# A change to a kernel

A Trainium2 kernel in raw Bass. Each change is traced through the code before it is run; then its result is given, and at the end why.

## The inputs

From the reference program:

~~~python
D_MODEL = 2048
BATCH = 1
SEQ = 256
DEPTH = 1
HEAD_DIM = 128
NSA_HEADS = 8
NSA_KV_HEADS = 2
CMP_LEN = 32
CMP_STRIDE = 16
CMP_HIDDEN = 2 * HEAD_DIM
SEL_BLOCK = 64
SEL_TOP_N = 16
NSA_WINDOW = 512
NSA_Q_CHUNK = 64
SWA_HEADS = 8
SWA_KV_HEADS = 2
SWA_WINDOW = 128
MOBA_HEADS = 8
MOBA_KV_HEADS = 2
MOBA_BLOCK = 256
MOBA_TOP_K = 3
MOBA_Q_CHUNK = 16
BAND_BLOCK = 128
N_BUCKETS = 32
BUCKET_MAX_DIST = 128
TOTAL_HEADS = NSA_HEADS + SWA_HEADS + MOBA_HEADS
N_BRANCHES = 3
MIX_WIDTH = NSA_HEADS * HEAD_DIM
D_FF = 4 * D_MODEL
RMS_EPS = 1e-6
NEG_INF = -1e30
FORCE_SCORE = 1e30
TINY = 1e-30
SPLIT_POINTS = tuple(int(v) for v in np.cumsum(SPLIT_SIZES)[:-1])
D_IN = sum(SPLIT_SIZES)
DEPTH_2 = 2
CHUNK = 64
Q_BLOCK = 128
NORM_EPS = 1e-6
A_HEADS = 8
A_HEAD_DIM = 128
IDX_HEADS = 16
IDX_DIM = 64
TOPK_MAX = 256
POOL_WINDOWS = (2, 4, 8, 16)
POOL_GROUP = 256
POOL_WIDTH = POOL_GROUP * len(POOL_WINDOWS)
C_HEADS = 8
Q_LORA = 512
KV_LORA = 256
QK_NOPE = 128
QK_ROPE = 64
def setup_inputs(seed=0):
    out = dict(first_inputs(seed))
    for name, value in second_inputs(seed + 1).items():
        if name != "x":
            out[name + "_2"] = value
    return out
def setup_inputs(seed=0):
    import zlib
    import numpy as np
    out = dict(_drawn_inputs(seed))
    spreads = {}
    factors = {'swa_sinks': 4.01,
     'norm_mix': 3.519,
     'q_norm_g_2': 8.0,
     'kv_norm_g_2': 4.335,
     'lru_ba_2': 200.0,
     'lru_bx_2': 153.408,
     'lru_conv_b_2': 64.0,
     'lru_wa_2': 35.768,
     'lru_lambda_2': 26.432,
     'lru_conv_w_2': 8.0,
     'lru_wx_2': 8.0}
    for name, (base, spread) in spreads.items():
        noise = np.random.default_rng([zlib.crc32(name.encode()), seed]).standard_normal(out[name].shape)
        drawn = base * np.exp(spread * noise) if base else spread * noise
        out[name] = jnp.asarray(drawn.astype(out[name].dtype))
    for name, factor in factors.items():
        out[name] = (out[name] * factor).astype(out[name].dtype)
    return out
~~~

## The kernel

This version passes the check below. Parts that the changes do not touch are left out, as marked.

~~~python
from contextlib import ExitStack
import numpy as np
import concourse.bass as bass
from concourse import mybir
F32 = mybir.dt.float32
F32R = mybir.dt.float32r
I32 = mybir.dt.int32
ALU = mybir.AluOpType
ACT = mybir.ActivationFunctionType
AX = mybir.AxisListType.X
P = 128
TOK = 256
D = 2048
KT = D // P
EPS = 1e-6
# ... lines 16 to 18 left out
RING = 8
SPLIT = 4
CHUNK = 1024
A_TAIL = 268
AB_TAIL = 368
BW = 512
NCH = 8
# ... lines 26 to 28 left out
HD = 128
A_COLS = 2560
GATE_COLS = 24
BC_COLS = 1536
# ... lines 33 to 70 left out
    k1, k0 = np.arange(256)[None, :], np.arange(128)[None, :]
# ... lines 72 to 85 left out
def build_program(nc, d):
    with ExitStack() as ctx:
        def sb(name, shape, dt=F32):
            return ctx.enter_context(nc.sbuf_tensor(name, shape, dt))
        def sem(name):
            return ctx.enter_context(nc.semaphore(name))
        xres = sb("xres", [P, 2, D])
# ... lines 93 to 96 left out
        lh = (sb("l_hi", [P, KT, TOK], F32R), sb("l_lo", [P, KT, TOK], F32R))
        mh = (sb("m_hi", [P, KT, TOK], F32R), sb("m_lo", [P, KT, TOK], F32R))
# ... lines 99 to 101 left out
        w_lo = sb("w_lo", [P, RING, CHUNK], F32R)
        w_hi = sb("w_hi", [P, RING, CHUNK], F32R)
        ident = sb("ident_sb", [P, P])
        pk = sb("pk_sb", [P, PACK_N])
        st = sb("stats", [P, 128])
# ... lines 107 to 110 left out
        late = sb("late", [P, 4096])
        main = sb("main", [P, 11136])
        ps = ctx.enter_context(nc.psum_tensor("ps", [P, 8, 512], F32))
# ... lines 114 to 123 left out
        hi_done, lo_done, chunk_used = sem("hi_done"), sem("lo_done"), sem("chunk_used")
        acc_free = sem("acc_free")
        rows_ready = sem("rows_ready")
        tp_done, thi_done, lhs_ready = sem("tp_done"), sem("thi_done"), sem("lhs_ready")
        cleared = sem("cleared")
        thi_half, lhs_half = sem("thi_half"), sem("lhs_half")
        x_in = [sem(f"x_in{i}") for i in range(4)]
        head_in, small_in, tb_in, scr_st, gain_in = sem("head_in"), sem("small_in"), sem("tb_in"), sem("scr_st"), sem("gain_in")
        setup_pe, setup_dve = sem("setup_pe"), sem("setup_dve")
        cw_ready, cmp_gelu, cmp_pe, cmp_done = sem("cw_ready"), sem("cmp_gelu"), sem("cmp_pe"), sem("cmp_done")
# ... lines 134 to 142 stand in the diff
        conv_a, conv_m, hid_hi, hid_ready = [sem(n) for n in ("conv_a", "conv_m", "hid_hi", "hid_ready")]
        aux_in, lru_v, lru_a, lru_p, rope_v, rope_a = [sem(n) for n in ("aux_in", "lru_v", "lru_a", "lru_p", "rope_v", "rope_a")]
        ST = {n: st[:, 2 * i:2 * i + 2] for i, n in enumerate(
            ("mean", "root", "rstd", "mean2", "root2", "rstd2", "rstd12", "rq", "rkv", "tmp0", "tmp1", "tmp2"))}
        ssp = st[:, 24:32].rearrange("p (a b) -> p a b", a=2)
        ssp2 = st[:, 32:40].rearrange("p (a b) -> p a b", a=2)
# ... lines 149 to 156 left out
        def acc(par, w=BW):
            return ps[:, 2 * par:2 * par + 2, 0:w]
# ... lines 159 to 196 left out
        def wait(eng, s, v):
            if not isinstance(v, int) or v > 0:
                eng.wait_ge(s, v)
# ... lines 200 to 203 left out
        def load_block(sp, q, w, row0, col, width=BW, nch=NCH, k0=0, kt=2):
# ... lines 205 to 210 left out
        def split_hi(act, q, ks):
            for k in ks:
                n = width(q, k)
                wait(act, raw_in[k % RING], 16 * (q + k // RING + 1))
                if n == 0:
                    act.wait_ge(hi_done, 8 * q + k)
                    act.sem_inc(hi_done, 1)
                    continue
                nc.scalar.activation(w_hi[:, k % RING, 0:n], raw[:, k % RING, 0:n], ACT.Copy).then_inc(hi_done, 1)
        def split_lo(dve, q, ks):
            for k in ks:
                n = width(q, k)
                dve.wait_ge(hi_done, 8 * q + k + 1)
                if n == 0:
                    dve.wait_ge(lo_done, 8 * q + k)
                    dve.sem_inc(lo_done, 1)
                    continue
                nc.vector.tensor_tensor(w_lo[:, k % RING, 0:n], raw[:, k % RING, 0:n], w_hi[:, k % RING, 0:n].bitcast(F32),
                                        ALU.subtract).then_inc(lo_done, 1)
        def mm_chunk(pe, q, k, lhs, kts, out, first, last, w=BW):
            pe.wait_ge(lo_done, 8 * q + k + 1)
            hi = w_hi[:, k % RING, 0:len(kts) * w].rearrange("p (a b) -> p a b", b=w)
            lo = w_lo[:, k % RING, 0:len(kts) * w].rearrange("p (a b) -> p a b", b=w)
            for j, kt in enumerate(kts):
                for tt in range(2):
                    xh = lhs[0][:, kt, tt * P:(tt + 1) * P]
                    xl = lhs[1][:, kt, tt * P:(tt + 1) * P]
                    o = out[:, tt, :]
                    nc.tensor.matmul(o, xh, hi[:, j, :], start=first and j == 0, stop=False)
# ... lines 240 to 245 stand in the diff
                turns(0)
            wait(pe, acc_free, u - 1)
# ... lines 248 to 262 left out
        def turn(pe, t, rows, ready, n=4):
            pe.wait_ge(*ready)
            wait(pe, lhs_ready, t)
            for j in range(n):
                for tt in range(2):
                    m = nc.tensor.transpose(tp4[:, j, tt * P:(tt + 1) * P], rows[:, tt, j * P:(j + 1) * P], ident[:])
            m.then_inc(tp_done, 1)
        def turn_hi(act, t, dst, gain=None, n=4):
            act.wait_ge(tp_done, t + 1)
            if gain is None:
                i = nc.scalar.activation(dst[0], tp4, ACT.Copy)
            else:
                for j in range(n):
                    i = nc.scalar.activation(dst[0][:, j, :], tp4[:, j, :], ACT.Copy, scale=gain[:, j:j + 1])
                    if j == 1 and n == 4:
                        i.then_inc(thi_half, 1)
            i.then_inc(thi_done, 1)
        def turn_lo(dve, t, dst, gain=None, n=4):
            if gain is None or n < 4:
                dve.wait_ge(thi_done, t + 1)
            if gain is None:
                i = nc.vector.tensor_tensor(dst[1], tp4, dst[0].bitcast(F32), ALU.subtract)
            else:
                for j in range(n):
                    if n == 4 and j == 0:
                        dve.wait_ge(thi_half, HALVES.index(t) + 1)
                    if n == 4 and j == 2:
                        dve.wait_ge(thi_done, t + 1)
                    i = nc.vector.scalar_tensor_tensor(dst[1][:, j, :], tp4[:, j, :], gain[:, j:j + 1],
                                                       dst[0][:, j, :].bitcast(F32), ALU.mult, ALU.subtract)
                    if n == 4 and j == 1:
                        i.then_inc(lhs_half, 1)
            i.then_inc(lhs_ready, 1)
        def tiles(lhs, kt):
            return (lhs[0][:, kt:kt + 4, :], lhs[1][:, kt:kt + 4, :])
        def gains(name, layer=0):
            a = PACK[name] + 16 * layer
            return pk[:, a:a + 16]
# ... lines 301 to 333 left out
        def pe_attend(pe, us, n0, e0, g0, T, between=None):
# ... lines 335 to 381 left out
        def act_attend(act, us, n0, e0, g0, T, between=None):
# ... lines 383 to 411 left out
        def dve_attend(dve, us, n0, g0, T, chain, between=None):
# ... lines 413 to 473 left out
        parts_d = [view(main, a, 2, BW) for a in (3072, 8272, 9296)]
# ... lines 475 to 483 left out
        macc = view(main, 0, 2, D)
        hid2 = view(main, 4096, 2, BW)
        cg, cv = view(main, 5120, 4, TOK), view(main, 6144, 4, TOK)
        fcw, fcb = view(main, 7168, 3, 64), main[:, 7360:7424]
        gpost_ffn = main[:, 7424:7424 + D]
        gpost_mix = late[:, 0:D]
        zc = view(main, 0, 2, CD_X)
        zx, zy = view(main, 1664, 2, 1024), view(main, 3712, 2, 1024)
        rr, ii = view(main, 1664, 8, TOK), view(main, 3712, 8, TOK)
        xin, xc = view(main, 5760, 8, 3 + TOK), view(main, 7832, 8, TOK)
        mul = view(main, 5760, 8, TOK)
        decay_a, gy = view(late, 0, 8, TOK), view(late, 2048, 8, TOK)
        zq, zkv = m_rows[:, :, 0:1536], l_rows[:, :, 1536:3584]
        parts_m = [macc[:, :, BW * b:BW * (b + 1)] for b in (1, 2, 3)]
# ... lines 498 to 506 left out
        T_CMP, T_MIX, T_O, T_MLP = 4, 5, 9, 13
# ... lines 508 to 511 left out
        E_B = turned_by(ua, len(ua) - 1)
        E_C, E_D, E_L = E_B + 8, E_B + 16, E_B + 24
        G_B, G_C, G_END = 8, 16, 24
        N_SMALL = 13
        O2, O4, O6 = 2, 4, 6
# ... lines 517 to 523 stand in the diff
                   [zab[:, tt, 2048 + HD * h:2048 + HD * (h + 1)] for tt in range(2)], sel_mask, (mh[0][:, h, :], mh[1][:, h, :]),
                   TD["qk"][h % 2][:, 0:TOK], TD["qk"][h % 2][:, TOK:2 * TOK])
              for h in range(HEADS)]
        um = [Unit([zq[:, tt, 192 * h:192 * h + HD] for tt in range(2)], [zkv[:, tt, 256 * h:256 * h + HD] for tt in range(2)],
                   [zkv[:, tt, 256 * h + HD:256 * h + 2 * HD] for tt in range(2)], cmask2, (mh[0][:, h, :], mh[1][:, h, :]),
# ... lines 529 to 536 stand in the diff
        AB_BLOCKS += [(BW * j, BW) for j in range(6)]
        AB_POOL = 5
        CD_BLOCKS = ((832, 512), (1344, 512), (1856, 512), (2368, 512), (0, 512), (512, 320))
        CD_LRU = 4
# ... lines 541 to 555 left out
        AMID_A, AMID_B, AMID_C = (4, 1, 32), (36, 1, 48), (4, 2, 24)
        OUT_ORDER = [(b, 1) for b in (1, 2, 3)] + [(0, 1), (0, 0)] + [(b, 0) for b in (1, 2, 3)]
        OUT_PARTS, OUT_ENDS = 12, (20, 24, 28, 32)
# ... lines 559 to 565 left out
        def _(sp):
# ... lines 567 to 637 left out
            for c in range(6):
                load_chunk(sp, Q_UP, O4 + c, d["w_q_up"][:, 256 * c:256 * (c + 1)].rearrange("(k p) n -> p k n", p=P))
            for c in range(4):
# ... lines 641 to 650 stand in the diff
            nc.gpsimd.memset(rel4, 0.0).then_inc(cleared, 1)
# ... lines 652 to 692 left out
            pool.wait_ge(gain_in, 16)
            for b in range(4):
                pool.wait_ge(squares_done, 16 + 4 * b + 2)
                o = xres[:, :, BW * b:BW * (b + 1)]
                g = gwide[:, BW * b:BW * (b + 1)].unsqueeze(1).to_broadcast([P, 2, BW])
# ... lines 698 to 704 stand in the diff
                    nc.gpsimd.tensor_tensor(o, o, g, ALU.mult).then_inc(merged, 1)
            def load_mixer_end(layer):
                pool.wait_ge(at_o, G_L if layer == 0 else G_ALL)
                pool.wait_ge(at_pv, N_L if layer == 0 else N_ALL)
                pool.dma_start(gpost_mix, d["mix_post"][layer:layer + 1, :].to_broadcast([P, D])).then_inc(gain_in, 16)
# ... lines 710 to 735 left out
        def _(pe):
# ... lines 737 to 902 left out
            for b, (c, w) in enumerate(AB_BLOCKS):
# ... lines 904 to 918 left out
                mm_block(pe, Q_AB + b, U_AB + b, b % 2, lh, w=w, k0=0 if b < AB_POOL else O2,
                         need=(lhs_ready, T_X1) if b == 0 else None, each=each)
            pe.wait_ge(ix_r, IDX_HEADS)
            pe.wait_ge(acc_free, U_AB + 11)
            def out_chunks(q, o, u, c0, c1):
                for c in range(c0, c1):
                    n = c // 4 if c < OUT_ENDS[0] - 4 else c // 4 - 1
                    first = c % 4 == 0 and c != OUT_ENDS[0] - 4
                    last = c % 4 == 3 and c != OUT_ENDS[0] - 5
                    if first and n != 3:
                        pe.wait_ge(acc_free, u + n if n < 3 else u + n - 1)
                    kt = 8 * OUT_ORDER[c // 4][1] + 2 * (c % 4)
                    mm_chunk(pe, q, o + c, mh, (kt, kt + 1), acc(n % 2 if n > 2 else 0), first, last)
            def mixer_out(q, o, u, other, us, n, e, g):
                pe.wait_ge(*other)
                pe_attend(pe, us, n, e, g, TD, lambda i: out_chunks(q, o, u, amid(AMID_OUT, i - 1), amid(AMID_OUT, i)))
                pe.wait_ge(at_qk, e + HEADS)
                out_chunks(q, o, u, OUT_PARTS, OUT_ENDS[0] - 4)
# ... lines 937 to 955 stand in the diff
                        pair(j)
# ... lines 957 to 966 stand in the diff
                    pe.wait_ge(squares_done, 64)
# ... lines 968 to 979 left out
            for b, (c, w) in enumerate(CD_BLOCKS):
                def each(c, b=b):
# ... lines 982 to 988 left out
                    if (b, c) == (5, 3):
# ... lines 990 to 997 stand in the diff
                u = U_UP + c // 2
# ... lines 999 to 1005 left out
            turn(pe, T_QR + 1, qrow.rearrange("p t h c -> p t (h c)"), (rope_v, 3))
            pe.wait_ge(lhs_ready, T_QR + 2)
# ... lines 1008 to 1014 stand in the diff
            def squares(rows, col, sums):
                for tt in range(2):
                    wait(act, squares_done, aseq[0] - 1)
# ... lines 1018 to 1023 stand in the diff
            def scaled(b, u, used, dst, scale, par, w=BW, func=ACT.Copy):
                act.wait_ge(chunk_used, used)
# ... lines 1026 to 1132 left out
                        turn_hi(act, t + 4 + b, tiles(lh, 4 * b), gains("mix_pre")[:, 4 * b:4 * b + 4])
# ... lines 1134 to 1162 left out
            for b, (c, w) in enumerate(AB_BLOCKS):
# ... lines 1164 to 1177 left out
                if b < 10:
                    for x in range(2):
                        if b == AB_POOL + 1:
                            index_step(6 + x)
# ... lines 1182 to 1207 stand in the diff
                        for val in range(2):
                            b = 12 * g + 2 * j + val
# ... lines 1210 to 1215 stand in the diff
                                act.wait_ge(lhs_ready, tn)
# ... lines 1217 to 1227 left out
                            if val:
                                n = (cn + 1) // 2
                                act.wait_ge(conv_ready, n)
# ... lines 1231 to 1246 stand in the diff
                for j in range(4):
# ... lines 1248 to 1266 left out
            for b, (c, w) in enumerate(CD_BLOCKS):
# ... lines 1268 to 1272 left out
                for x in range(2 if b == 0 else 0, 6):
# ... lines 1274 to 1281 left out
                    if b == CD_LRU + 1 and x == 5:
                        act.wait_ge(rope_v, 1)
                        nc.scalar.activation(sinv, ang, ACT.Sin)
                        nc.scalar.activation(half, ang, ACT.Sin, scale=0.5).then_inc(rope_a, 1)
# ... lines 1286 to 1288 left out
                    if x == 2 and b == 5:
# ... lines 1290 to 1307 stand in the diff
                scaled(0, 0, 8 * Q_UP + O4 + n, lambda tt: z[:, tt, c:c + BW], ST["rq"] if j < 3 else ST["rkv"], (U_UP + j) % 2)
            act.wait_ge(lru_v, 3)
            nc.scalar.activation(mh[0][:, 8:16, :], xc, ACT.Copy).then_inc(lru_a, 1)
            act.wait_ge(tp_done, T_QR + 1)
# ... lines 1312 to 1320 stand in the diff
            def chain(i):
                seq[0] += 1
                i.then_inc(dve_seq, 1)
                dve.wait_ge(dve_seq, seq[0])
            def mean_square(n, out, sums, width=D):
                dve.wait_ge(squares_done, n)
                chain(nc.vector.tensor_reduce(out, sums, AX, ALU.add))
                nc.vector.tensor_scalar(out, out, 1.0 / width, EPS, ALU.mult, ALU.add).then_inc(stat_v, 1)
            def inverse(k, out, rt):
                dve.wait_ge(stat_a, k + 1)
                nc.vector.reciprocal(out, rt).then_inc(stat_v, 1)
# ... lines 1332 to 1456 left out
                        turn_lo(dve, t + 4 + b, tiles(lh, 4 * b), gains("mix_pre")[:, 4 * b:4 * b + 4])
# ... lines 1458 to 1463 left out
            chain(nc.vector.tensor_reduce(ST["tmp0"], ssp2, AX, ALU.add))
            dve.wait_ge(stat_v, 6)
            chain(nc.vector.tensor_tensor(ST["tmp1"], ST["rstd"], ST["rstd"], ALU.mult))
            chain(nc.vector.tensor_tensor(ST["tmp0"], ST["tmp0"], ST["tmp1"], ALU.mult))
# ... lines 1468 to 1474 left out
                nc.vector.tensor_scalar(xres[:, tt, :], xres[:, tt, :], ST["rstd"][:, tt:tt + 1], None, ALU.mult)
# ... lines 1476 to 1566 left out
            def store_m(used, u, par, b, add):
# ... lines 1568 to 1570 left out
                if add:
                    i = nc.vector.tensor_tensor(o, acc(par), o, ALU.add)
# ... lines 1573 to 1598 stand in the diff
                    if i > 0 and done % 4 == 0 and done > amid(AMID_OUT, i - 2):
                        dve.wait_ge(chunk_used, 8 * q + o + done)
                        nc.vector.tensor_copy(parts[done // 4 - 1], acc(0)).then_inc(acc_free, 1)
                    split_lo(dve, q, range(o + (SPLIT if i == 0 else split_to(AMID_OUT, i - 1)), o + split_to(AMID_OUT, i)))
# ... lines 1603 to 1611 stand in the diff
                    if b == 0:
# ... lines 1613 to 1619 stand in the diff
                        for val in range(2):
                            b = 12 * g + 2 * j + val
# ... lines 1622 to 1640 left out
                            if val:
                                dve.wait_ge(hid_hi, n)
                                nc.vector.tensor_tensor(mh[1][:, 4 * j:4 * j + 4, :], cg, mh[0][:, 4 * j:4 * j + 4, :].bitcast(F32),
# ... lines 1644 to 1658 stand in the diff
            def conv(g, c):
# ... lines 1660 to 1681 left out
            for b in range(6):
# ... lines 1683 to 1685 left out
                for x in range(2 if b == 0 else 0, 8 if b < 5 else 6):
# ... lines 1687 to 1699 left out
                    if b == 5 and x == 4:
                        nc.vector.scalar_tensor_tensor(mul, mul, 1.0, rr, ALU.add, ALU.mult).then_inc(lru_v, 1)
            turn_lo(dve, T_CQ + 1, tiles(mh, 12), pk[:, PACK["kv_norm"]:PACK["kv_norm"] + 2], n=2)
# ... lines 1703 to 1709 stand in the diff
            dve.wait_ge(lru_a, 7)
# ... lines 1711 to 1746 left out
            nc.vector.tensor_tensor(mh[1][:, 8:16, :], xc, mh[0][:, 8:16, :].bitcast(F32), ALU.subtract).then_inc(lru_v, 1)
            for n in range(2):
# ... lines 1749 to 1761 stand in the diff
        return np.ascontiguousarray(v.reshape(-1, P).T)
# ... lines 1763 to 1800 left out
~~~

## The check

Each version is built for the chip and then run in the instruction-level simulator with its race detector on. The run must end, and the outputs must be finite and agree with the reference within bounds. A version can fail by a data race, a semaphore race, a deadlock, NaN or inf, wrong values, a read of memory that it has not written, or a refusal by the build. The simulator fills memory that was never written with NaN and refuses most reads of bytes that still belong to an earlier tile. The race detector takes semaphore waits and drains, with what follows from them, as order. Queue order serves between TensorE's matmuls and transposes, except in the row-tile case below; on another engine it does not order a compute instruction's write after an earlier compute instruction's read, whatever the distance. It also counts as data races, when nothing orders them, two engines on one PSUM bank and 32-partition quadrant, reads included; two matmuls from different row tiles of one tiling mode into one bank and quadrant; and two Pool instructions in which different Q7 cores both read or both write the same 16 partitions, the cores being counted from each operand's start partition. A wait on an engine's compute instruction covers its earlier compute instructions. Most reads of SBUF or PSUM bytes last written under another tensor's name are refused, padding included.

## Change 1, to the kernel above

~~~diff
--- before.py
+++ after.py
@@ -134,9 +134,11 @@
         merged = sem("merged")
         dve_seq, squares_done, pool_seq = sem("dve_seq"), sem("squares_done"), sem("pool_seq")
         stat_v, stat_a = sem("stat_v"), sem("stat_a")
+        tt_done, half_out, x_rows, xt_pe, xt_hi, xt_lo, norm_v = [sem(n) for n in (
+            "tt_done", "half_out", "x_rows", "xt_pe", "xt_hi", "xt_lo", "norm_v")]
         at_t, at_qk, at_s, at_l, at_mx, at_e, at_r, at_p = [sem("at_" + n) for n in ("t", "qk", "s", "l", "mx", "e", "r", "p")]
         at_pt, at_ptc, at_pv, at_pvg, at_ohi, at_o = [sem("at_" + n) for n in ("pt", "ptc", "pv", "pvg", "ohi", "o")]
-        out_st, out_ready = sem("out_st"), sem("out_ready")
+        out_st = sem("out_st")
         pool_pe, pool_dve, pool_act, lru_pe, conv_ready = [sem(n) for n in ("pool_pe", "pool_dve", "pool_act", "lru_pe", "conv_ready")]
         sp_v, sp_a = sem("sp_v"), sem("sp_a")
         ix_rows, ix_t, ix_q, ix_s, ix_r, ix_d = [sem("ix_" + n) for n in ("rows", "t", "q", "s", "r", "d")]
@@ -240,6 +242,18 @@
                     nc.tensor.matmul(o, xh, lo[:, j, :], start=False, stop=False)
                     m = nc.tensor.matmul(o, xl, hi[:, j, :], start=False, stop=last and j == len(kts) - 1)
             m.then_inc(chunk_used, 1)
+        def mm_half(pe, q, k, lhs, kts, out, tt, first, last, w=BW):
+            pe.wait_ge(lo_done, 8 * q + k + 1)
+            hi = w_hi[:, k % RING, 0:len(kts) * w].rearrange("p (a b) -> p a b", b=w)
+            lo = w_lo[:, k % RING, 0:len(kts) * w].rearrange("p (a b) -> p a b", b=w)
+            o = out[:, tt, :]
+            for j, kt in enumerate(kts):
+                xh = lhs[0][:, kt, tt * P:(tt + 1) * P]
+                xl = lhs[1][:, kt, tt * P:(tt + 1) * P]
+                nc.tensor.matmul(o, xh, hi[:, j, :], start=first and j == 0, stop=False)
+                nc.tensor.matmul(o, xh, lo[:, j, :], start=False, stop=False)
+                m = nc.tensor.matmul(o, xl, hi[:, j, :], start=False, stop=last and j == len(kts) - 1)
+            return m
         def mm_block(pe, q, u, par, lhs, k0=0, nch=NCH, kt0=0, w=BW, hook=None, need=None, turns=None,
                      hook_at=1, each=None, turn_at=1):
             if turns is not None:
@@ -517,7 +531,7 @@
         UP_CHUNKS = (2, 4, 6, 7, 8, 9, 10)
         Q_AB, Q_ABO, Q_F0, Q_CD, Q_UP, Q_CDO, Q_F1 = 68, 79, 83, 107, 113, 114, 118
         U_AB, U_ABO, U_F0, U_CD, U_UP, U_CDO, U_F1 = 72, 83, 90, 114, 120, 127, 134
-        T_X1, T_PU, T_ABX, T_F0, T_FX, T_CD, T_CQ, T_QR, T_CDX, T_F1 = 29, 33, 35, 39, 55, 59, 63, 65, 67, 71
+        T_X1, T_PU, T_F0, T_CD, T_CQ, T_QR, T_F1 = 29, 33, 35, 51, 55, 57, 59
         def conv_tiles(g, j, val):
             return (FF2 * val + D * g + BW * j) // P
         ud = [Unit([zab[:, tt, HD * h:HD * (h + 1)] for tt in range(2)], [zab[:, tt, 1024 + HD * h:1024 + HD * (h + 1)] for tt in range(2)],
@@ -529,8 +543,10 @@
                    TD["qk"][h % 2][:, 0:TOK], TD["qk"][h % 2][:, TOK:2 * TOK], scale=SM_MLA,
                    rope=(qrT[ROPE * (h % 2):ROPE * (h % 2 + 1), h // 2, :], krT[ROPE * (h % 2):ROPE * (h % 2 + 1), :]))
               for h in range(HEADS)]
-        HALVES = [t + b for t in (0, T_O, T_X1, T_ABX, T_FX) for b in range(4)] + [T_CQ] + [T_CDX + b for b in range(4)]
-        X_ROWS = {T_ABX: 16, T_FX: 20, T_CDX: 24}
+        HALVES = [t + b for t in (0, T_O, T_X1) for b in range(4)] + [T_CQ]
+        X_TURNS = [(0, 0), (1, 0), (0, 1), (1, 1), (2, 0), (2, 1), (3, 0), (3, 1)]
+        SQ_POST, SQ_NEXT = (32, 48, 68, 84), (40, 56, 76)
+        GAINS_IN = (4, 5, 8, 9)
         N_D, N_L, N_ALL = N_END, N_END + 8, N_END + 16
         G_D, G_L, G_ALL = G_END, G_END + 8, G_END + 16
         AB_BLOCKS = [(AB_KI + AB_TAIL * j, AB_TAIL) for j in range(3)] + [(AB_QI + BW * j, BW) for j in range(2)]
@@ -641,10 +657,11 @@
                 load_chunk(sp, Q_UP, O4 + 6 + c, d["w_kv_up"][:, BW * c:BW * (c + 1)].rearrange("(k p) n -> p k n", p=P))
             load_out(Q_CDO, O6, d["cd_w_out"])
             load_ffn(Q_F1, O6, 1)
-            for b in range(4):
-                sp.wait_ge(out_ready, b + 1)
-                sp.dma_start(d["out"][:, BW * b:BW * (b + 1)].rearrange("(t p) n -> p t n", p=P),
-                             xres[:, :, BW * b:BW * (b + 1)]).then_inc(out_st, 16)
+            for tt in range(2):
+                for h in range(2):
+                    sp.wait_ge(x_rows, 24 + 4 * tt + 2 * h + 2)
+                    sp.dma_start(d["out"][P * tt:P * (tt + 1), 2 * BW * h:2 * BW * (h + 1)],
+                                 xres[:, tt, 2 * BW * h:2 * BW * (h + 1)]).then_inc(out_st, 16)
             sp.wait_ge(out_st, 64)
         @block.gpsimd
         def _(pool):
@@ -698,7 +715,7 @@
                 nc.gpsimd.tensor_tensor(o, o, g, ALU.mult).then_inc(merged, 1)
             def scaled_out(squares0, gwide, gains_in):
                 pool.wait_ge(*gains_in)
-                for b in range(4):
+                for b in range(3):
                     pool.wait_ge(squares_done, squares0 + 2 * b + 2)
                     o = macc[:, :, BW * b:BW * (b + 1)]
                     g = gwide[:, BW * b:BW * (b + 1)].unsqueeze(1).to_broadcast([P, 2, BW])
@@ -937,19 +954,56 @@
                 pe.wait_ge(at_l, n + HEADS)
                 pe.wait_ge(at_ptc, n + HEADS)
                 pe.wait_ge(at_o, g + HEADS)
-                out_chunks(q, o, u, OUT_ENDS[0] - 4, OUT_ENDS[3])
-            def new_x(x_t):
-                return lambda b: turn(pe, x_t + b, xres[:, :, BW * b:BW * (b + 1)], (rows_ready, X_ROWS[x_t] + b + 1))
-            def ffn(q, o, u, t, x_t, h):
+                out_chunks(q, o, u, OUT_ENDS[0] - 4, OUT_ENDS[2])
+                pe.wait_ge(acc_free, u + 5)
+            def turn_half(s, i):
+                b, tt = X_TURNS[i]
+                pe.wait_ge(x_rows, 8 * s + i + 1)
+                if i > 1:
+                    pe.wait_ge(xt_lo, 16 * s + 2 * (i - 1))
+                for j in range(4):
+                    a = BW * b + P * j
+                    m = nc.tensor.transpose(ps[:, 4 + i % 2, P * j:P * (j + 1)], xres[:, tt, a:a + P], ident[:])
+                m.then_inc(xt_pe, 1)
+            def last_chunks(s, q, k, kt0, out, first):
+                for i in range(4):
+                    kt = kt0 + 2 * i
+                    m = mm_half(pe, q, k + i, mh, (kt, kt + 1), out, 0, first and i == 0, i == 3)
+                m.then_inc(tt_done, 1)
+                for i in range(4):
+                    kt = kt0 + 2 * i
+                    m = mm_half(pe, q, k + i, mh, (kt, kt + 1), out, 1, first and i == 0, i == 3)
+                    m.then_inc(chunk_used, 1)
+                    if s < 3 and i > 1:
+                        turn_half(s, i - 2)
+            def first_block(s, q, k, out):
+                def turned(c, tt):
+                    pe.wait_ge(xt_lo, 16 * s + 2 * X_TURNS.index((c // 2, tt)) + c % 2 + 1)
+                for c in range(4):
+                    turned(c, 0)
+                    mm_half(pe, q, k + c, lh, (2 * c, 2 * c + 1), out, 0, c == 0, False)
+                    if c > 1:
+                        turn_half(s, c)
+                for c in range(4):
+                    turned(c, 1)
+                    m = mm_half(pe, q, k + c, lh, (2 * c, 2 * c + 1), out, 1, c == 0, False)
+                    m.then_inc(chunk_used, 1)
+                    turn_half(s, 4 + c)
+                for c in range(4, NCH):
+                    turned(c, 1)
+                    mm_chunk(pe, q, k + c, lh, (2 * c, 2 * c + 1), out, False, c == NCH - 1)
+            def ffn(s, q, o, u, t, h):
                 for g in range(2):
                     def pair(j, first=False):
                         def before():
                             turn(pe, t + 8 * g + 2 * j - 1, hid2, (acc_free, u + 12 * g + 2 * j))
                         def mine():
                             turn(pe, t + 8 * g + 2 * j, hid2, (acc_free, u + 12 * g + 2 * j + 1))
-                        mm_block(pe, q + 12 * g + 2 * j, u + 12 * g + 2 * j, 0 if u % 2 == 0 else 1, lh, k0=o,
-                                 need=(lhs_ready, x_t) if first and g == 0 else None, hook=None if first else before,
-                                 turns=new_x(x_t) if first and g == 0 else None)
+                        par = 0 if u % 2 == 0 else 1
+                        if first and g == 0:
+                            first_block(s, q, o, acc(par))
+                        else:
+                            mm_block(pe, q + 12 * g + 2 * j, u + 12 * g + 2 * j, par, lh, k0=o, hook=None if first else before)
                         mm_block(pe, q + 12 * g + 2 * j + 1, u + 12 * g + 2 * j + 1, 1 if u % 2 == 0 else 0, lh, k0=o, hook=mine)
                     pair(0, first=True)
                     with pe.Fori(1, 4) as j:
@@ -957,10 +1011,17 @@
                     for b in range(4):
                         def last():
                             turn(pe, t + 8 * g + 7, hid2, (acc_free, u + 12 * g + 8))
+                        if g == 1 and b == 3:
+                            pe.wait_ge(acc_free, u + 22)
+                            for c in range(4):
+                                mm_chunk(pe, q + 23, o + c, mh, (2 * c, 2 * c + 1), acc((u + 3) % 2), c == 0, False)
+                            last_chunks(s + 1, q + 23, o + 4, 8, acc((u + 3) % 2), False)
+                            continue
                         mm_block(pe, q + 12 * g + 8 + b, u + 12 * g + 8 + b, (u + b) % 2, mh, k0=o,
                                  need=(hid_ready, h + 4 * g) if b == 0 else None, hook=last if b == 0 else None)
             mixer_out(Q_ABO, O2, U_ABO, (pool_dve, 6), ud, N_D, E_D, G_D)
-            ffn(Q_F0, O2, U_F0, T_F0, T_ABX, 0)
+            last_chunks(0, Q_ABO, O2 + OUT_ENDS[2], 0, acc(0), True)
+            ffn(0, Q_F0, O2, U_F0, T_F0, 0)
             def lru_round(n):
                 if n == 0:
                     pe.wait_ge(lo_done, 8 * (Q_CD + CD_LRU) + O2 + 2)
@@ -990,8 +1051,10 @@
                         turn(pe, T_CQ, zc[:, :, 0:BW], (acc_free, U_CD + 5))
                 if b == CD_LRU:
                     lru_round(0)
-                mm_block(pe, Q_CD + b, U_CD + b, (U_CD + b) % 2, lh, k0=O2 if b < CD_LRU else O4, w=w,
-                         need=(lhs_ready, T_FX) if b == 0 else None, turns=new_x(T_FX) if b == 0 else None, each=each)
+                if b == 0:
+                    first_block(1, Q_CD, O2, acc(U_CD % 2))
+                    continue
+                mm_block(pe, Q_CD + b, U_CD + b, (U_CD + b) % 2, lh, k0=O2 if b < CD_LRU else O4, w=w, each=each)
             turn(pe, T_CQ + 1, zc[:, :, BW:BW + 256], (acc_free, U_CD + 6), n=2)
             pe.wait_ge(lhs_ready, T_CQ + 2)
             for c in range(6):
@@ -1008,7 +1071,8 @@
             pe.wait_ge(acc_free, U_UP + 7)
             pe.wait_ge(squares_done, 68)
             mixer_out(Q_CDO, O6, U_CDO, (lru_v, 4), um, N_L, E_L, G_L)
-            ffn(Q_F1, O6, U_F1, T_F1, T_CDX, 8)
+            last_chunks(2, Q_CDO, O6 + OUT_ENDS[2], 0, acc(0), True)
+            ffn(2, Q_F1, O6, U_F1, T_F1, 8)
         @block.scalar
         def _(act):
             aseq = [0]
@@ -1018,6 +1082,14 @@
                     aseq[0] += 1
                     i = nc.scalar.activation(ps[:, 6 + tt, 0:rows.shape[2]], rows[:, tt, :], ACT.Square,
                                              accum_out=sums[:, tt, col:col + 1]).then_inc(squares_done, 1)
+            def square(row, total):
+                wait(act, squares_done, aseq[0] - 1)
+                aseq[0] += 1
+                nc.scalar.activation(ps[:, 6 + aseq[0] % 2, 0:BW], row, ACT.Square, scale=float(D) ** -0.5,
+                                     accum_out=total).then_inc(squares_done, 1)
+            def squares_m(b):
+                for tt in range(2):
+                    square(macc[:, tt, BW * b:BW * (b + 1)], ssp[:, tt, b:b + 1])
             def root(k, out, mean):
                 act.wait_ge(stat_v, 2 * k + 1)
                 nc.scalar.activation(out, mean, ACT.Sqrt).then_inc(stat_a, 1)
@@ -1182,26 +1254,50 @@
                         split_hi(act, q, (o + 12 + x,))
                 if b == 3:
                     pool_in(0)
-            def mixer_out(q, o, u, us, n, e, g, k, t, gain):
+            def mixer_out(q, o, u, us, n, e, g):
                 act_attend(act, us, n, e, g, TD, lambda i: split_hi(
                     act, q, range(o + (SPLIT if i == 0 else split_to(AMID_OUT, i - 1)), o + split_to(AMID_OUT, i))))
                 at = split_to(AMID_OUT, HEADS + 3)
-                for b, end in enumerate(OUT_ENDS):
-                    split_hi(act, q, range(o + at, o + end + SPLIT))
-                    at = end + SPLIT
+                for b, end in enumerate(OUT_ENDS[:3]):
+                    to = end + SPLIT + b // 2
+                    split_hi(act, q, range(o + at, o + to))
+                    at = to
                     act.wait_ge(acc_free, u + 3 + b + 1)
-                    squares(macc[:, :, BW * b:BW * (b + 1)], b, ssp)
-                new_x(q + 4, o, k, t, gain)
-            def new_x(q, o, k, t, gain):
-                root(k, ST["root"], ST["mean"])
-                for b in range(4):
-                    turn_hi(act, t + b, tiles(lh, 4 * b), gain[:, 4 * b:4 * b + 4])
-                    squares(xres[:, :, BW * b:BW * (b + 1)], b, ssp)
-                    if 0 < b < 3:
-                        split_hi(act, q, (o + 2 * b + 2, o + 2 * b + 3))
-                root(k + 1, ST["root"], ST["mean"])
-                act.wait_ge(stat_v, 2 * k + 4)
-            def ffn(q, o, u, t, c0, layer, end):
+                    squares_m(b)
+            def post_square(s, tt):
+                act.wait_ge(half_out, 2 * s + tt + 1)
+                square(macc[:, tt, 3 * BW:4 * BW], ssp[:, tt, 3:4])
+            def x_square(s, i):
+                b, tt = X_TURNS[i]
+                act.wait_ge(x_rows, 8 * s + i + 1)
+                square(xres[:, tt, BW * b:BW * (b + 1)], ssp2[:, tt, b:b + 1])
+            def x_hi(s, i, gain):
+                b, tt = X_TURNS[i]
+                act.wait_ge(xt_pe, 8 * s + i + 1)
+                for j in range(4):
+                    k = 4 * b + j
+                    m = nc.scalar.activation(lh[0][:, k, P * tt:P * (tt + 1)], ps[:, 4 + i % 2, P * j:P * (j + 1)], ACT.Copy,
+                                             scale=gain[:, k:k + 1])
+                    if j % 2 == 1:
+                        m.then_inc(xt_hi, 1)
+            def seam(s, q, o, k0, gain):
+                split_hi(act, q, range(o + k0, o + 4))
+                post_square(s, 0)
+                x_square(s, 0)
+                x_square(s, 1)
+                x_hi(s, 0, gain)
+                x_hi(s, 1, gain)
+                post_square(s, 1)
+                split_hi(act, q, (o + 4, o + 5))
+                for i in (2, 3, 4):
+                    x_hi(s, i, gain)
+                split_hi(act, q, (o + 6,))
+                for i in (5, 6, 7):
+                    x_hi(s, i, gain)
+                split_hi(act, q, (o + 7,))
+                for i in range(2, 8):
+                    x_square(s, i)
+            def ffn(s, q, o, u, t, c0, layer):
                 act.wait_ge(gain_in, 16 * (4 + 4 * layer))
                 for g in range(2):
                     for j in range(4):
@@ -1210,6 +1306,8 @@
                             tn = t + 8 * g + 2 * j + val
                             cn = c0 + 8 * g + 2 * j + val
                             split_hi(act, q + b, range(o + 8, o + 12))
+                            if b == 0:
+                                act.wait_ge(norm_v, s + 1)
                             wait(act, tp_done, tn)
                             scaled(0, 0, 8 * (q + b) + o + 8, lambda tt: hid2[:, tt, :], ST["rstd"], (u + b) % 2)
                             if val:
@@ -1231,16 +1329,17 @@
                                 nc.scalar.activation(mh[0][:, 4 * j:4 * j + 4, :], cg, ACT.Copy).then_inc(hid_hi, 1)
                     for b in range(4):
                         x = q + 12 * g + 8 + b
-                        if not (end and g == 1 and b == 3):
-                            split_hi(act, x, range(o + 8, o + 12))
+                        if g == 1 and b == 3:
+                            continue
+                        split_hi(act, x, range(o + 8, o + 12))
                         if g == 1:
                             act.wait_ge(acc_free, u + 12 * g + 9 + b)
-                            squares(macc[:, :, BW * b:BW * (b + 1)], b, ssp)
-                        if g == 0 or b < 3:
-                            split_hi(act, x, range(o + 12, o + 16))
-            mixer_out(Q_ABO, O2, U_ABO, ud, N_D, E_D, G_D, 4, T_ABX, gains("ffn_pre"))
-            ffn(Q_F0, O2, U_F0, T_F0, 0, 0, False)
-            new_x(Q_CD, O2, 6, T_FX, gains("mix_pre", 1))
+                            squares_m(b)
+                        split_hi(act, x, range(o + 12, o + 16))
+            mixer_out(Q_ABO, O2, U_ABO, ud, N_D, E_D, G_D)
+            seam(0, Q_F0, O2, 1, gains("ffn_pre"))
+            ffn(0, Q_F0, O2, U_F0, T_F0, 0, 0)
+            seam(1, Q_CD, O2, 0, gains("mix_pre", 1))
             def lru_gates(n):
                 dst, bias = (rr, "ba") if n < 2 else (ii, "bx")
                 act.wait_ge(lru_pe, n + 1)
@@ -1290,18 +1389,20 @@
                         turn_hi(act, T_CQ, tiles(mh, 8), pk[:, PACK["q_norm"]:PACK["q_norm"] + 4])
                 dst = [lambda tt, z=z, a=a: z[:, tt, a:a + BW] for z in (zx, zy) for a in (0, BW)]
                 dst += [lambda tt: zc[:, tt, 0:512], lambda tt: zc[:, tt, 512:832]]
+                if b == 0:
+                    act.wait_ge(norm_v, 2)
                 scaled(0, 0, 8 * q + o + 8, dst[b], ST["rstd"], (U_CD + b) % 2, w=w)
                 if b < 5:
                     split_hi(act, q, (o + 12, o + 13))
             turn_hi(act, T_CQ + 1, tiles(mh, 12), pk[:, PACK["kv_norm"]:PACK["kv_norm"] + 2], n=2)
             squares(zc[:, :, 0:512], 0, ssp)
             squares(zc[:, :, 512:768], 1, ssp)
-            act.wait_ge(stat_v, 17)
+            act.wait_ge(stat_v, 9)
             nc.scalar.activation(ST["root"], ST["mean"], ACT.Sqrt)
             nc.scalar.activation(ST["root2"], ST["mean2"], ACT.Sqrt).then_inc(stat_a, 1)
             act.wait_ge(lru_v, 2)
             nc.scalar.activation(mul, mul, ACT.Sqrt, scale=-1.0).then_inc(lru_a, 1)
-            act.wait_ge(stat_v, 18)
+            act.wait_ge(stat_v, 10)
             for j, n in enumerate(UP_CHUNKS):
                 split_hi(act, Q_UP, range(O4 + 4 + (UP_CHUNKS[j - 1] if j else 0), O4 + 4 + n))
                 z, c = (zq, BW * j) if j < 3 else (zkv, BW * (j - 3))
@@ -1312,9 +1413,11 @@
             nc.scalar.activation(krT, tp4[:, 0, :], ACT.Copy).then_inc(thi_done, 1)
             act.wait_ge(tp_done, T_QR + 2)
             nc.scalar.activation(qrT, tp4, ACT.Copy).then_inc(thi_done, 1)
-            mixer_out(Q_CDO, O6, U_CDO, um, N_L, E_L, G_L, 9, T_CDX, gains("ffn_pre", 1))
-            ffn(Q_F1, O6, U_F1, T_F1, 16, 1, True)
-            root(11, ST["root"], ST["mean"])
+            mixer_out(Q_CDO, O6, U_CDO, um, N_L, E_L, G_L)
+            seam(2, Q_F1, O6, 1, gains("ffn_pre", 1))
+            ffn(2, Q_F1, O6, U_F1, T_F1, 16, 1)
+            post_square(3, 0)
+            post_square(3, 1)
         @block.vector
         def _(dve):
             seq = [0]
@@ -1573,26 +1676,75 @@
                 else:
                     i = nc.vector.tensor_copy(o, acc(par))
                 i.then_inc(acc_free, 1)
-            def normed(k, n, m0, b, sem_, tt_last=True):
-                dve.wait_ge(merged, m0 + b + 1)
-                o = xres[:, :, BW * b:BW * (b + 1)]
-                for tt in range(2):
-                    i = nc.vector.scalar_tensor_tensor(o[:, tt, :], macc[:, tt, BW * b:BW * (b + 1)], ST["rstd"][:, tt:tt + 1],
-                                                       o[:, tt, :], ALU.mult, ALU.add)
-                i.then_inc(sem_, 1)
-            def new_x(q, o, k, n, m0, t, gain):
-                mean_square(n, ST["mean"], ssp)
-                inverse(k, ST["rstd"], ST["root"])
-                dve.wait_ge(stat_v, 2 * k + 2)
-                for b in range(5):
-                    if b < 4:
-                        normed(k, n, m0, b, rows_ready)
-                    if b > 0:
-                        turn_lo(dve, t + b - 1, tiles(lh, 4 * b - 4), gain[:, 4 * b - 4:4 * b])
-                    if 1 < b < 4:
-                        split_lo(dve, q, (o + 2 * b, o + 2 * b + 1))
-                mean_square(n + 8, ST["mean"], ssp)
-                inverse(k + 1, ST["rstd"], ST["root"])
+            def post_sums(s):
+                dve.wait_ge(squares_done, SQ_POST[s] + 6)
+                chain(nc.vector.tensor_reduce(ST["tmp0"], ssp[:, :, 0:3], AX, ALU.add))
+                chain(nc.vector.tensor_scalar(ST["tmp0"], ST["tmp0"], EPS, None, ALU.add))
+            def last_half(s, u, par, tt, old, gpost):
+                if tt == 0:
+                    dve.wait_ge(tt_done, s + 1)
+                    dve.wait_ge(acc_free, u)
+                    dve.wait_ge(gain_in, 16 * GAINS_IN[s])
+                o = macc[:, tt, 3 * BW:4 * BW]
+                i = nc.vector.tensor_tensor(o, acc(par)[:, tt, :], old[:, tt, :], ALU.add)
+                i.then_inc(half_out, 1)
+                dve.wait_ge(half_out, 2 * s + tt + 1)
+                i = nc.vector.tensor_tensor(hid2[:, tt, :], o, gpost[:, 3 * BW:4 * BW], ALU.mult)
+                if tt == 1:
+                    i.then_inc(acc_free, 1)
+                else:
+                    chain(i)
+            def post_rstd(s, tt):
+                dve.wait_ge(squares_done, SQ_POST[s] + 7 + (tt if s == 3 else 3 * tt))
+                chain(nc.vector.tensor_scalar(ST["tmp1"][:, tt:tt + 1], ssp[:, tt, 3:4], ST["tmp0"][:, tt:tt + 1], -0.5, ALU.add, ALU.mult))
+            def normed(s, b, tt):
+                if b < 3:
+                    dve.wait_ge(merged, 13 + 3 * s + b + 1)
+                o = xres[:, tt, BW * b:BW * (b + 1)]
+                m = macc[:, tt, BW * b:BW * (b + 1)] if b < 3 else hid2[:, tt, :]
+                nc.vector.scalar_tensor_tensor(o, m, ST["tmp1"][:, tt:tt + 1], o, ALU.mult, ALU.add).then_inc(x_rows, 1)
+            def x_lo(s, i, gain):
+                b, tt = X_TURNS[i]
+                for j in range(4):
+                    k = 4 * b + j
+                    if j % 2 == 0:
+                        dve.wait_ge(xt_hi, 2 * (8 * s + i) + j // 2 + 1)
+                    cols = slice(P * tt, P * (tt + 1))
+                    m = nc.vector.scalar_tensor_tensor(lh[1][:, k, cols], ps[:, 4 + i % 2, P * j:P * (j + 1)], gain[:, k:k + 1],
+                                                       lh[0][:, k, cols].bitcast(F32), ALU.mult, ALU.subtract)
+                    if j % 2 == 1:
+                        m.then_inc(xt_lo, 1)
+            def seam(s, q, o, k0, u, par, old, gpost, gain):
+                split_lo(dve, q, range(o + k0, o + 4))
+                post_sums(s)
+                last_half(s, u, par, 0, old, gpost)
+                post_rstd(s, 0)
+                normed(s, 0, 0)
+                normed(s, 1, 0)
+                x_lo(s, 0, gain)
+                dve.wait_ge(chunk_used, 8 * q + o)
+                last_half(s, u, par, 1, old, gpost)
+                x_lo(s, 1, gain)
+                post_rstd(s, 1)
+                normed(s, 0, 1)
+                normed(s, 1, 1)
+                split_lo(dve, q, (o + 4,))
+                x_lo(s, 2, gain)
+                normed(s, 2, 0)
+                x_lo(s, 3, gain)
+                normed(s, 2, 1)
+                normed(s, 3, 0)
+                x_lo(s, 4, gain)
+                normed(s, 3, 1)
+                x_lo(s, 5, gain)
+                split_lo(dve, q, (o + 5,))
+                x_lo(s, 6, gain)
+                split_lo(dve, q, (o + 6,))
+                x_lo(s, 7, gain)
+                split_lo(dve, q, (o + 7,))
+                dve.wait_ge(squares_done, SQ_POST[s] + 16)
+                chain(nc.vector.tensor_reduce(ST["tmp2"], ssp2, AX, ALU.add))
+                nc.vector.tensor_scalar(ST["rstd"], ST["tmp2"], EPS, -0.5, ALU.add, ALU.mult).then_inc(norm_v, 1)
             def mixer_out(q, o, u, us, n, g, parts):
                 def out_amid(i):
                     done = amid(AMID_OUT, i - 1)
@@ -1603,9 +1755,10 @@
                 dve_attend(dve, us, n, g, TD, chain, out_amid)
                 out_amid(HEADS + 4)
                 at = split_to(AMID_OUT, HEADS + 4)
-                for b, end in enumerate(OUT_ENDS):
-                    split_lo(dve, q, range(o + at, o + end + SPLIT))
-                    at = end + SPLIT
+                for b, end in enumerate(OUT_ENDS[:3]):
+                    to = end + SPLIT + b // 2
+                    split_lo(dve, q, range(o + at, o + to))
+                    at = to
                     dve.wait_ge(chunk_used, 8 * q + o + end)
                     dve.wait_ge(acc_free, u + 3 + b)
                     to, a = macc[:, :, BW * b:BW * (b + 1)], acc((3 + b) % 2)
@@ -1613,7 +1766,7 @@
                         nc.vector.tensor_copy(to, a).then_inc(acc_free, 1)
                     else:
                         nc.vector.tensor_tensor(to, a, parts[b - 1], ALU.add).then_inc(acc_free, 1)
-            def ffn(q, o, u, t, c0, layer, end):
+            def ffn(q, o, u, t, c0, layer):
                 dve.wait_ge(gain_in, 16 * (4 + 4 * layer))
                 for g in range(2):
                     for j in range(4):
@@ -1644,15 +1797,16 @@
                                                         ALU.subtract).then_inc(hid_ready, 1)
                     for b in range(4):
                         x = q + 12 * g + 8 + b
-                        if not (end and g == 1 and b == 3):
-                            split_lo(dve, x, range(o + 8, o + 12))
+                        if g == 1 and b == 3:
+                            continue
+                        split_lo(dve, x, range(o + 8, o + 12))
                         store_m(8 * x + o + 8, u + 12 * g + 8 + b, (u + b) % 2, b, g == 1)
-                        if g == 0 or b < 3:
-                            split_lo(dve, x, range(o + 12, o + 16))
+                        split_lo(dve, x, range(o + 12, o + 16))
+            macc3 = macc[:, :, 3 * BW:4 * BW]
             mixer_out(Q_ABO, O2, U_ABO, ud, N_D, G_D, parts_d)
-            new_x(Q_F0, O2, 4, 40, 13, T_ABX, gains("ffn_pre"))
-            ffn(Q_F0, O2, U_F0, T_F0, 0, 0, False)
-            new_x(Q_CD, O2, 6, 56, 17, T_FX, gains("mix_pre", 1))
+            seam(0, Q_F0, O2, 1, U_ABO + 6, 0, parts_d[2], gpost_mix, gains("ffn_pre"))
+            ffn(Q_F0, O2, U_F0, T_F0, 0, 0)
+            seam(1, Q_CD, O2, 0, U_F0 + 23, (U_F0 + 3) % 2, macc3, gpost_ffn, gains("mix_pre", 1))
             def tap(c, n):
                 a = PACK["lru_w"] + 8 * c + n
                 return pk[:, a:a + 1]
@@ -1703,7 +1857,7 @@
             dve.wait_ge(squares_done, 68)
             nc.vector.tensor_scalar(ST["mean"], ssp[:, :, 0], 1.0 / 512, EPS, ALU.mult, ALU.add)
             nc.vector.tensor_scalar(ST["mean2"], ssp[:, :, 1], 1.0 / 256, EPS, ALU.mult, ALU.add).then_inc(stat_v, 1)
-            dve.wait_ge(stat_a, 9)
+            dve.wait_ge(stat_a, 5)
             nc.vector.reciprocal(ST["rq"], ST["root"])
             nc.vector.reciprocal(ST["rkv"], ST["root2"]).then_inc(stat_v, 1)
             split_lo(dve, Q_UP, (O4 + 4,))
@@ -1749,13 +1903,16 @@
                 dve.wait_ge(thi_done, T_QR + n + 1)
                 dve.sem_inc(lhs_ready, 1)
             mixer_out(Q_CDO, O6, U_CDO, um, N_L, G_L, parts_m)
-            new_x(Q_F1, O6, 9, 76, 21, T_CDX, gains("ffn_pre", 1))
-            ffn(Q_F1, O6, U_F1, T_F1, 16, 1, True)
-            mean_square(92, ST["mean"], ssp)
-            inverse(11, ST["rstd"], ST["root"])
-            dve.wait_ge(stat_v, 24)
-            for b in range(4):
-                normed(11, 92, 25, b, out_ready)
+            seam(2, Q_F1, O6, 1, U_CDO + 6, 0, parts_m[2], gpost_mix, gains("ffn_pre", 1))
+            ffn(Q_F1, O6, U_F1, T_F1, 16, 1)
+            post_sums(3)
+            for tt in range(2):
+                if tt == 1:
+                    dve.wait_ge(chunk_used, 8 * (Q_F1 + 23) + O6 + 8)
+                last_half(3, U_F1 + 23, (U_F1 + 3) % 2, tt, macc3, gpost_ffn)
+                post_rstd(3, tt)
+                for b in range(4):
+                    normed(3, b, tt)
 def layout(inputs):
     a = {k: np.asarray(v) for k, v in inputs.items()}
     def cols(v):
~~~

### Trace

1. Hunks in order.
   - Semaphores: adds `tt_done, half_out, x_rows, xt_pe, xt_hi, xt_lo, norm_v`; drops `out_ready`.
   - `mm_half`: the three split matmuls for one token half `tt`.
   - Constants: T_ABX, T_FX and T_CDX go, T_F0 and later shift; X_TURNS, SQ_POST, SQ_NEXT and GAINS_IN arrive.
   - SP: four output stores wait on `x_rows`.
   - Pool: `scaled_out` covers 3 blocks instead of 4.
   - PE: `turn_half` (banks 4 and 5), `last_chunks`, `first_block`; `ffn` and the CD block 0 use them.
   - ACT: `square`, `post_square`, `x_square`, `x_hi`, `seam`; `norm_v` waits; stat_v 17/18 become 9/10.
   - DVE: `post_sums`, `last_half`, `post_rstd`, `normed`, `x_lo`, `seam`; stat_a 9 becomes 5; a new tail.

2. Turn numbers. Three groups of four turns are removed. T_F0 = 33+2 = 35, and 16 turns give T_CD = 51. T_CQ = 55 and T_QR = 57 keep the old spacing, and T_F1 = 59 follows the two turns from T_QR. HALVES drops the same groups. Consistent.

3. Counts. `squares_done` per seam: 6 from `squares_m`, 2 from `post_square`, 8 from `x_square`, so 16. From 32 this reaches 48, then 64, then 4 squares of zc give 68, then 84 and finally 92. These match SQ_POST. `post_rstd` waits for base+7 at tt 0. For tt 1 it waits for base+10, because two `x_square` come between; at s=3 it waits for base+8. Four remaining roots leave stat_v at 8 and stat_a at 4, so 9, 5 and 10 fit.

4. Can the seam deadlock? For s=0, PE does half 0 and `tt_done`, then half-1 chunks 0 to 2, then `turn_half(0,0)`, which waits for x_rows 1. DVE gets there with `last_half(0)`, `post_rstd(0)` and `normed(0,0,0)`, before its `chunk_used` wait. PE then does chunk 3 and turn 1. DVE's `x_lo(0,0)` needs only turn 0 and ACT's `x_hi`. In `first_block`, c=2 waits xt_lo 3 and turn 2 needs x_rows 3. Second loop c=0 waits xt_lo 5, and turn 4 needs x_rows 5 and xt_lo 6. At c=3, turn 7 needs xt_lo 12, which is `x_lo` 5, issued before `split_lo(o+5)`. No cycle is found.

5. Does `first_block` overwrite the accumulator too early? At s=0 both use `acc(0)`, banks 0 and 1. Bank 0 is rewritten after xt_lo 1, which follows `last_half` tt 0 on DVE. Bank 1 is rewritten after xt_lo 5, which follows `last_half` tt 1. A wait on an engine's compute instruction covers its earlier compute instructions, so this is ordered.

6. Do bank uses in the turns collide? PE writes `ps[:, 4 + i % 2, P * j:P * (j + 1)]` for j 0 to 3: 512 fp32, exactly one 2 KiB bank. For reuse by turn i, it waits `xt_lo, 16 * s + 2 * (i - 1)`, which is both halves of turn i-2. PE against its readers is ordered.

7. ACT against DVE on that bank. ACT `x_hi` reads four 128-column pieces of bank 4+i%2 and increments with `if j % 2 == 1: m.then_inc(xt_hi, 1)`. DVE `x_lo` waits `dve.wait_ge(xt_hi, 2 * (8 * s + i) + j // 2 + 1)` at j=0 and j=2.
   - Turn s=0, i=0: ACT j=1 brings xt_hi to 1, and j=3 brings it to 2. DVE's first wait is for 1. It then reads bank 4 columns 0–127 and 128–255.
   - ACT's next instructions, j=2 and j=3, read bank 4 columns 256–511. Does anything hold DVE until they finish? DVE's second wait, for 2, comes only after its own j=0 and j=1 reads. Does anything hold ACT until DVE's reads finish? ACT's only wait in `x_hi` is `xt_pe`, before j=0. No.
   - So ACT j=2,3 and DVE j=0,1 are unordered on one bank, across all 128 partitions. The Trainium skill's PSUM page says two engines on the same bank and quadrant collide, ScalarE reads against VectorE reads and disjoint columns included.

8. Is that a pattern the older code used safely? `turn_hi` also signals after j=1, but its `tp4[:, j, :]` pieces are 256 wide. A bank holds 512, so if tp4 starts on a bank boundary, j 0,1 and j 2,3 lie in different banks; its definition is left out. The new pieces are 128 wide, so the half signal now splits inside one bank. The finding holds for every turn: i=3 in bank 5 (xt_hi 7 and 8), and i=7 likewise (15 and 16).

9. Remaining banks. `square` alternates banks 6 and 7 on ACT only, and between consecutive `square` calls waits `squares_done, aseq[0] - 1` for the earlier write to that bank. No new conflict is seen there.

10. Values. `square` uses `scale=float(D) ** -0.5`, so each accumulator column holds its block's share of the mean square. `post_rstd` then computes `(ssp + tmp0)` with `-0.5, ALU.add, ALU.mult`, which is -0.5·(mean square + EPS). The removed path took Sqrt and reciprocal. For a mean square of 1 the result is -0.5 instead of about 1. The `ST["rstd"]` line at the end of the seam does the same. Outputs would therefore be finite or possibly overflow, but wrong. An inverse root is nowhere else computed on this path.

11. Other places. `hid2` in `last_half` is written after `tt_done`, behind PE's earlier turns; ACT's next `hid2` write follows `norm_v`, which comes after the `normed` reads. `gpost_ffn` spans main 7424–9472 and overlaps `parts_d[2]` from 9296; the wait before its load is left out, so nothing is concluded there. SQ_NEXT is unused.

12. Weighing. The normalisation by multiplication gives wrong numbers for certain, but unless they overflow it shows only when outputs are compared. The unordered ACT and DVE reads of one bank are met earlier, in the first seam, and the race detector counts them by order, whatever the timing. The forecast is a data race on PSUM bank 4 in `x_hi` against `x_lo`, with wrong values as the fault behind it.

Verdict before the run: it fails with a data race (chance of passing: 2 in 100).

### Result

The version failed with a data race.

~~~text
PsumBankConflict: PSUM bank conflict (core 0): DVE READ(ps) and the earlier Activation READ(ps) both use PSUM bank 4, partitions 0-31, and nothing orders them: the earlier instruction is Activation instruction #1109 and engine DVE is only synchronized with Activation instructions through #1107.
Prior Instruction I-19511 : ACT Activation out=[dt.float32r@l_hi_set+768:[[4096, 128], [1, 128]]] in=[dt.float32@ps_set+2432:[[4096, 128], [1, 128]], 0, dt.float32@pk_sb_set+67:[[182, 128], [1, 1]], 0] func=ActivationFunctionType.Copy  update:S[xt_hi]++1
Current Instruction I-23807 : DVE TensorScalarPtr wait:S[xt_hi]>=1 out=[dt.float32r@l_lo_set:[[4096, 128], [1, 128]]] in=[dt.float32@ps_set+2048:[[4096, 128], [1, 128]], dt.float32@pk_sb_set+64:[[182, 128], [1, 1]], dt.float32@l_hi_set:[[4096, 128], [1, 128]]] op0=AluOpType.mult reverse0=False op1=AluOpType.subtract reverse1=False apply_transpose=False is_tensor_scalar_addr=False is_scalar_tensor_tensor=True is_tensor_tensor_scan=False negate_second_output=False 
~~~

## Why change 1 failed

Another version passed the same check. Against the failing version (the hunks that bear on the fault; 7 others are left out):

~~~diff
--- before.py
+++ after.py
@@ -242,6 +243,8 @@
                     nc.tensor.matmul(o, xh, lo[:, j, :], start=False, stop=False)
                     m = nc.tensor.matmul(o, xl, hi[:, j, :], start=False, stop=last and j == len(kts) - 1)
             m.then_inc(chunk_used, 1)
+        def x_bank(i, j):
+            return ps[:, 4 + 2 * (i % 2) + j // 2, P * (j % 2):P * (j % 2 + 1)]
         def mm_half(pe, q, k, lhs, kts, out, tt, first, last, w=BW):
             pe.wait_ge(lo_done, 8 * q + k + 1)
             hi = w_hi[:, k % RING, 0:len(kts) * w].rearrange("p (a b) -> p a b", b=w)
@@ -501,6 +504,7 @@
         fcw, fcb = view(main, 7168, 3, 64), main[:, 7360:7424]
         gpost_ffn = main[:, 7424:7424 + D]
         gpost_mix = late[:, 0:D]
+        junk = [late[:, 2944 + BW * j:2944 + BW * (j + 1)] for j in range(2)]
         zc = view(main, 0, 2, CD_X)
         zx, zy = view(main, 1664, 2, 1024), view(main, 3712, 2, 1024)
         rr, ii = view(main, 1664, 8, TOK), view(main, 3712, 8, TOK)
@@ -963,7 +967,7 @@
                     pe.wait_ge(xt_lo, 16 * s + 2 * (i - 1))
                 for j in range(4):
                     a = BW * b + P * j
-                    m = nc.tensor.transpose(ps[:, 4 + i % 2, P * j:P * (j + 1)], xres[:, tt, a:a + P], ident[:])
+                    m = nc.tensor.transpose(x_bank(i, j), xres[:, tt, a:a + P], ident[:])
                 m.then_inc(xt_pe, 1)
             def last_chunks(s, q, k, kt0, out, first):
                 for i in range(4):
@@ -1085,7 +1089,7 @@
             def square(row, total):
                 wait(act, squares_done, aseq[0] - 1)
                 aseq[0] += 1
-                nc.scalar.activation(ps[:, 6 + aseq[0] % 2, 0:BW], row, ACT.Square, scale=float(D) ** -0.5,
+                nc.scalar.activation(junk[aseq[0] % 2], row, ACT.Square, scale=float(D) ** -0.5,
                                      accum_out=total).then_inc(squares_done, 1)
             def squares_m(b):
                 for tt in range(2):
@@ -1276,18 +1286,19 @@
                 act.wait_ge(xt_pe, 8 * s + i + 1)
                 for j in range(4):
                     k = 4 * b + j
-                    m = nc.scalar.activation(lh[0][:, k, P * tt:P * (tt + 1)], ps[:, 4 + i % 2, P * j:P * (j + 1)], ACT.Copy,
+                    m = nc.scalar.activation(lh[0][:, k, P * tt:P * (tt + 1)], x_bank(i, j), ACT.Copy,
                                              scale=gain[:, k:k + 1])
                     if j % 2 == 1:
                         m.then_inc(xt_hi, 1)
             def seam(s, q, o, k0, gain):
+                sqrt_table()
                 split_hi(act, q, range(o + k0, o + 4))
-                post_square(s, 0)
+                post_root(s, 0)
                 x_square(s, 0)
                 x_square(s, 1)
                 x_hi(s, 0, gain)
                 x_hi(s, 1, gain)
-                post_square(s, 1)
+                post_root(s, 1)
                 split_hi(act, q, (o + 4, o + 5))
                 for i in (2, 3, 4):
                     x_hi(s, i, gain)
@@ -1710,7 +1724,7 @@
                     if j % 2 == 0:
                         dve.wait_ge(xt_hi, 2 * (8 * s + i) + j // 2 + 1)
                     cols = slice(P * tt, P * (tt + 1))
-                    m = nc.vector.scalar_tensor_tensor(lh[1][:, k, cols], ps[:, 4 + i % 2, P * j:P * (j + 1)], gain[:, k:k + 1],
+                    m = nc.vector.scalar_tensor_tensor(lh[1][:, k, cols], x_bank(i, j), gain[:, k:k + 1],
                                                        lh[0][:, k, cols].bitcast(F32), ALU.mult, ALU.subtract)
                     if j % 2 == 1:
                         m.then_inc(xt_lo, 1)
~~~

The message names DVE instruction I-23807 and Activation instruction I-19511. In `x_hi` the four reads are `ps[:, 4 + i % 2, P * j:P * (j + 1)]`, 128 columns each, so all four lie in one 512-column bank. `if j % 2 == 1: m.then_inc(xt_hi, 1)` releases DVE after j=1.

The offsets confirm it. 2432 = 4·512 + 384 is bank 4, j=3 (gain column 67). 2048 is bank 4, j=0 (gain column 64), waiting `xt_hi>=1`. So this is turn 0 of seam 0. The wait covers Activation through #1107, which is j=1; #1109 is j=3, and nothing in `x_lo` or `x_hi` orders it with DVE's j=0 read.

The deciding rule is in the task's check and on the PSUM page: two engines on one bank and quadrant conflict, reads included.

In the repair `x_bank` uses `4 + 2 * (i % 2) + j // 2`, so j=0,1 and j=2,3 use different banks, in the transposes, `x_hi` and `x_lo` alike. Turns now fill banks 4 to 7, so the squares' output moves from banks 6 and 7 to `junk` in `late`. This cures the overlap. A chip would be harmed too if the reads coincide: the page measured ScalarE-read with VectorE-read raising `PSUM_COLLISION` with wrong data (this kernel not run on one).

The trace in hindsight. The forecast was right. Step 7 decided it: it put ACT's j=2,3 and DVE's j=0,1 in one bank with only the half signal between them, and the message shows that pair at turn 0. Step 8's account of the older `turn_hi` rests on left-out `tp4`, as it said; the result does not settle it. Step 10's missing inverse root was never run as an outcome. The printed hunks of the passing version call `sqrt_table()` and put `post_root` in place of `post_square`; the bodies of both are left out. Step 4's no-deadlock finding and the left-out load order in step 11 are not tested by this stop, which came first.

To carry over. When a half-way signal lets a second engine start on a PSUM tile, recount which bank each piece falls in after the piece width changes, because two engines reading disjoint columns of one bank and quadrant still conflict.
